# A change to a kernel

A Trainium2 kernel in raw Bass. Each change is traced through the code before it is run; then its result is given, and at the end why.

## The inputs

From the reference program:

~~~python
D_MODEL = 1024
BATCH = 1
SEQ = 512
DEPTH = 1
HG_HEADS = 4
HG_KDIM = 128
HG_VDIM = 128
HG_WIDTH = HG_HEADS * HG_VDIM
HG_FDIM = HG_HEADS * HG_KDIM
HG_CHUNK = 64
ATT_HEADS = 4
ATT_HEAD_DIM = 128
ATT_WIDTH = ATT_HEADS * ATT_HEAD_DIM
IDX_HEADS = 8
IDX_DIM = 64
INDEX_TOPK_MAX = 256
QUERY_BLOCK = 128
D_MIX = HG_WIDTH + ATT_WIDTH
ROPE_THETA = 500000.0
ROPE_FRACTION = 4
D_FF = -(-8 * D_MODEL // (3 * 256)) * 256
N_MOD = 6
EPS = 1e-6
IN_SIZES = (HG_FDIM, HG_FDIM, HG_WIDTH, HG_WIDTH,
            ATT_WIDTH, ATT_WIDTH, ATT_WIDTH,
            IDX_HEADS * IDX_DIM, IDX_DIM, IDX_HEADS)
D_IN = sum(IN_SIZES)
kernel_name = "hymba_hgrn2_dsa_block"
_drawn_inputs = setup_inputs
def setup_inputs(seed: int = 0) -> dict:
    key = jax.random.key(seed)
    ks = jax.random.split(key, 20)
    nrm = lambda k, shape, s: jax.random.normal(k, shape, jnp.float32) * s
    gain = lambda k, shape: 1.0 + 0.02 * jax.random.normal(k, shape, jnp.float32)
    x = nrm(ks[0], (BATCH, SEQ, D_MODEL), 1.0)
    c = nrm(ks[1], (BATCH, D_MODEL), 1.0)
    positions = (jnp.arange(SEQ, dtype=jnp.int32)[None, :]
                 + jax.random.randint(ks[2], (BATCH, 1), 0, 4096, dtype=jnp.int32))
    return {
        "x": x,
        "c": c,
        "positions": positions,
        "w_ada": nrm(ks[3], (DEPTH, D_MODEL, N_MOD * D_MODEL), 0.5 * D_MODEL ** -0.5),
        "b_ada": nrm(ks[4], (DEPTH, N_MOD * D_MODEL), 0.01),
        "norm_pre_mix": gain(ks[5], (DEPTH, D_MODEL)),
        "norm_post_mix": gain(ks[6], (DEPTH, D_MODEL)),
        "norm_pre_ffn": gain(ks[7], (DEPTH, D_MODEL)),
        "norm_post_ffn": gain(ks[8], (DEPTH, D_MODEL)),
        "w_in": nrm(ks[9], (DEPTH, D_MODEL, D_IN), D_MODEL ** -0.5),
        "hgrn_lower_bound": nrm(ks[10], (DEPTH + 1, HG_FDIM), 1.0),
        "hgrn_out_norm": gain(ks[11], (DEPTH, HG_WIDTH)),
        "idx_k_norm_w": gain(ks[12], (DEPTH, IDX_DIM)),
        "idx_k_norm_b": nrm(ks[13], (DEPTH, IDX_DIM), 0.02),
        "w_out": nrm(ks[14], (DEPTH, D_MIX, D_MODEL), D_MIX ** -0.5),
        "w_ffn_in": nrm(ks[15], (DEPTH, D_MODEL, 2 * D_FF), D_MODEL ** -0.5),
        "w_ffn_out": nrm(ks[16], (DEPTH, D_FF, D_MODEL), D_FF ** -0.5),
    }
def setup_inputs(seed=0):
    import zlib
    import numpy as np
    out = dict(_drawn_inputs(seed))
    spreads = {}
    factors = {'b_ada': 3.092,
     'norm_pre_mix': 4.832,
     'norm_post_mix': 8.0,
     'norm_pre_ffn': 22.583,
     'norm_post_ffn': 35.699,
     'hgrn_out_norm': 8.0,
     'idx_k_norm_w': 8.0,
     'idx_k_norm_b': 8.0}
    for name, (base, spread) in spreads.items():
        noise = np.random.default_rng([zlib.crc32(name.encode()), seed]).standard_normal(out[name].shape)
        drawn = base * np.exp(spread * noise) if base else spread * noise
        out[name] = __import__('jax').numpy.asarray(drawn.astype(out[name].dtype))
    for name, factor in factors.items():
        out[name] = (out[name] * factor).astype(out[name].dtype)
    return out
~~~

## The kernel

This version passes the check below. Parts that the changes do not touch are left out, as marked.

~~~python
from contextlib import ExitStack
import numpy as np
import concourse.bass as bass
from concourse import mybir
P = 128
D_MODEL = 1024
SEQ = 512
HG_HEADS = 4
ATT_HEADS = 4
HEAD = 128
IDX_HEADS = 8
IDX_DIM = 64
TOPK = min(256, SEQ // 4)
D_FF = -(-8 * D_MODEL // (3 * 256)) * 256
ROPE_THETA = 500000.0
EPS = 1e-6
KT = D_MODEL // P
TT = SEQ // P
FT = D_FF // P
COL_Q, COL_F, COL_I, COL_G = 0, 512, 1024, 1536
COL_AQ, COL_AK, COL_AV, COL_IQ, COL_IK = 2048, 2560, 3072, 3584, 4096
IK_COLS = IDX_DIM + IDX_HEADS
D_IN = COL_IK + IK_COLS
G_IDX, G_HG, G_ATT, G_OUT, G_FIN, G_FOUT = 0, 5, 21, 33, 41, 85
N_GROUPS = G_FOUT + FT
U_HG, U_ATT, U_OUT, U_FIN, U_FOUT = (1, 1, 1, 2), (5, 5, 5), (9, 9), (13, 13, 9, 6), (24, 24)
LEVELS = 10
ROUNDS = TOPK // 8
NEG = -1e30
TAKEN = -3e38
C_BADA, C_C, C_PRE_MIX, C_POST_MIX, C_PRE_FFN, C_POST_FFN, C_ONORM, C_LB = 0, 48, 56, 64, 72, 80, 88, 92
N_PRM = 100
def build(nc, x, c, positions, w_ada, b_ada, norm_pre_mix, norm_post_mix, norm_pre_ffn, norm_post_ffn, w_in,
          hgrn_lower_bound, hgrn_out_norm, idx_k_norm_w, idx_k_norm_b, w_out, w_ffn_in, w_ffn_out, rope_const, out):
    f32, f32r, u32, i32 = mybir.dt.float32, mybir.dt.float32r, mybir.dt.uint32, mybir.dt.int32
    ALU, ACT = mybir.AluOpType, mybir.ActivationFunctionType
    ds = bass.ds
    ctx = ExitStack()
    with ctx:
        def sb(name, cols, dt=f32, parts=P):
            return ctx.enter_context(nc.sbuf_tensor(name, [parts, cols], dt))
        def sem(name):
            return ctx.enter_context(nc.semaphore(name))
# ... lines 44 to 76 left out
        def part(t, at, n=SEQ):
            return t[:, at:at + n]
# ... lines 79 to 105 left out
        ps = [ctx.enter_context(nc.psum_tensor(f"ps{b}", [P, SEQ], f32)) for b in range(8)]
        const_step, consts = sem("const_step"), sem("consts")
        prm_loaded, x_loaded, pos_loaded = sem("prm_loaded"), sem("x_loaded"), sem("pos_loaded")
        x_again = sem("x_again")
        prm_mm, prm_ok, silu_ok, lbd_ok, lb_ok = sem("prm_mm"), sem("prm_ok"), sem("silu_ok"), sem("lbd_ok"), sem("lb_ok")
        small = sem("small")
        ada_loaded = [sem(f"ada_loaded{s}") for s in range(2)]
        ada_used, mod_ok, scale_ok = sem("ada_used"), sem("mod_ok"), sem("scale_ok")
        w_loaded = [sem(f"w_loaded{s}") for s in range(4)]
        hi_ok, lo_ok, group_done = sem("hi_ok"), sem("lo_ok"), sem("group_done")
        acc_free = [sem(f"acc_free{b}") for b in range(2)]
        ang_step, sin_ok = sem("ang_step"), sem("sin_ok")
        ss_ok, ln_ok, rstd_ok, xn_ok = sem("ss_ok"), sem("ln_ok"), sem("rstd_ok"), sem("xn_ok")
        xt_mm, h32_ok, hhi_ok, hlo_ok = sem("xt_mm"), sem("h32_ok"), sem("hhi_ok"), sem("hlo_ok")
        idx_raw, idx_swap, idx_t, idx_ok = sem("idx_raw"), sem("idx_swap"), sem("idx_t"), sem("idx_ok")
        ikm_mm, ikc_ok, iksq_ok, ikv_mm, ikln, ikr_ok = (sem(n) for n in (
            "ikm_mm", "ikc_ok", "iksq_ok", "ikv_mm", "ikln", "ikr_ok"))
        ikn_step, ikn_ok, ikd_mm, ik_ok, wt_mm, wt_ok = (sem(n) for n in (
            "ikn_step", "ikn_ok", "ikd_mm", "ik_ok", "wt_mm", "wt_ok"))
        sc_mm, sc_relu, sc_acc, causal_ok = sem("sc_mm"), sem("sc_relu"), sem("sc_acc"), sem("causal_ok")
        top_max, top_rep, bias_ok = sem("top_max"), sem("top_rep"), sem("bias_ok")
        f_sig, f_ok, hp_ok, q_ok, i_raw, iv_mm, iv_ok, g_ok, gs_ok = (sem(n) for n in (
            "f_sig", "f_ok", "hp_ok", "q_ok", "i_raw", "iv_mm", "iv_ok", "g_ok", "gs_ok"))
        lvl_ready, lvl_mm, lvl_out, tot_ok = sem("lvl_ready"), sem("lvl_mm"), sem("lvl_out"), sem("tot_ok")
        o_mm, osq_ok, oss_mm, oln_ok, ors_ok, on_ok, hg_out = (sem(n) for n in (
            "o_mm", "osq_ok", "oss_mm", "oln_ok", "ors_ok", "on_ok", "hg_out"))
        a_raw, a_swap, a_t, a_rope, v_mm, v_ok = (sem(n) for n in ("a_raw", "a_swap", "a_t", "a_rope", "v_mm", "v_ok"))
        lg_mm, lg_ok, nm_ok, exp_ok, ri_ok, p_ok, pt_mm, pt_ok, pv_mm, att_out = (sem(n) for n in (
            "lg_mm", "lg_ok", "nm_ok", "exp_ok", "ri_ok", "p_ok", "pt_mm", "pt_ok", "pv_mm", "att_out"))
        gc_ok, diag_ok, gate_mm, gate_ok = sem("gc_ok"), sem("diag_ok"), sem("gate_mm"), sem("gate_ok")
        xs_hi, xs_ok = sem("xs_hi"), sem("xs_ok")
        ysq_ok, yss_ok, yln_ok, yrs_ok, yt_ok, res_ok = (sem(n) for n in (
            "ysq_ok", "yss_ok", "yln_ok", "yrs_ok", "yt_ok", "res_ok"))
        silu_done, act_ok = [sem(f"silu_done{v}") for v in range(2)], [sem(f"act_ok{v}") for v in range(2)]
        stored = sem("stored")
        block = ctx.enter_context(nc.Block())
        def idx_slot(n):
            return (n + 3) % 4, (1 if n == 4 else 0)
        @block.sync
        def _(sp):
            rows = [(C_BADA, b_ada, 48), (C_C, c, 8), (C_PRE_MIX, norm_pre_mix, 8), (C_POST_MIX, norm_post_mix, 8),
                    (C_PRE_FFN, norm_pre_ffn, 8), (C_POST_FFN, norm_post_ffn, 8), (C_ONORM, hgrn_out_norm, 4)]
            for at, src, n in rows:
                sp.dma_start(prm_rows[at:at + n, :], src.rearrange("o (n p) -> (o n) p", p=P)).then_inc(prm_loaded, 16)
            sp.dma_start(prm_rows[C_LB:C_LB + 8, :],
                         hgrn_lower_bound.rearrange("o (n p) -> (o n) p", p=P)).then_inc(prm_loaded, 16)
            for t in range(TT):
                sp.dma_start(xr[:, t * D_MODEL:(t + 1) * D_MODEL], x[0, t * P:(t + 1) * P, :]).then_inc(x_loaded, 16)
            def load_ada(cc, slot, wait=None):
                if wait is not None:
                    sp.wait_ge(ada_used, wait)
                sp.dma_start(adaw[slot][:, :].rearrange("p (k n) -> p k n", k=KT),
                             w_ada[0].rearrange("(k p) n -> p k n", p=P)[:, :, ds(cc * 256, 256)]
                             ).then_inc(ada_loaded[slot], 16)
            load_ada(0, 0)
            load_ada(1, 1)
            sp.dma_start(pos_i[:, :].bitcast(i32), positions.broadcast_to([P, SEQ])).then_inc(pos_loaded, 16)
            sp.dma_start(rc[:, :], rope_const).then_inc(pos_loaded, 16)
            sp.dma_start(knorm[0:IDX_DIM, 0:1], idx_k_norm_w.rearrange("o p -> p o")).then_inc(pos_loaded, 16)
            sp.dma_start(knorm[0:IDX_DIM, 1:2], idx_k_norm_b.rearrange("o p -> p o")).then_inc(pos_loaded, 16)
            with sp.Fori(1, 4) as i:
                load_ada(2 * i, 0, 2 * i - 1)
                load_ada(2 * i + 1, 1, 2 * i)
            def load_cols(src, col, n, slot):
                sp.dma_start(w_raw[slot][:, 0:KT * n].rearrange("p (k n) -> p k n", k=KT),
                             src[0].rearrange("(k p) n -> p k n", p=P)[:, :, ds(col, n)]).then_inc(w_loaded[slot], 16)
            def load_rows(src, k, slot):
                sp.dma_start(w_raw[slot][:, :], src[0][ds(k * P, P), :]).then_inc(w_loaded[slot], 16)
            for n in range(5):
                if n == 4:
                    sp.wait_ge(lo_ok, 1)
                    load_cols(w_in, COL_IK, IK_COLS, 3)
                else:
                    load_cols(w_in, COL_IQ + n * P, P, idx_slot(n)[0])
            hg_cols = (COL_F, COL_Q, COL_I, COL_G)
            def load_hg(h, j):
                sp.wait_ge(lo_ok, h * 4 + (j + 2))
                load_cols(w_in, h * P + hg_cols[j], P, j)
            def load_att(h, j):
                sp.wait_ge(lo_ok, h * 3 + (19 + j))
                load_cols(w_in, h * P + (COL_AQ, COL_AK, COL_AV)[j], P, j)
            def hg_pass(h, last):
                load_ada(h * 4 + 8, 0, h * 4 + 7)
                load_ada(h * 4 + 9, 1, h * 4 + 8)
                load_hg(h, 2)
                load_hg(h, 3)
                for j in range(2):
                    if last:
                        load_att(0, j)
                    else:
                        load_hg(h + 1, j)
                load_ada(h * 4 + 10, 0, h * 4 + 9)
                load_ada(h * 4 + 11, 1, h * 4 + 10)
            load_hg(0, 0)
            load_hg(0, 1)
            with sp.Fori(0, HG_HEADS - 1) as h:
                hg_pass(h, False)
            hg_pass(HG_HEADS - 1, True)
            load_att(0, 2)
            with sp.Fori(1, ATT_HEADS) as h:
                for j in range(3):
                    load_att(h, j)
            with sp.Fori(0, 4) as i:
                for u in range(2):
                    sp.wait_ge(lo_ok, i * 2 + (32 + u))
                    load_rows(w_out, i * 2 + u, u)
            sp.wait_ge(att_out, ATT_HEADS)
            for t in range(TT):
                sp.dma_start(xr[:, t * D_MODEL:(t + 1) * D_MODEL], x[0, t * P:(t + 1) * P, :]).then_inc(x_again, 16)
            with sp.Fori(0, FT // 2) as i:
                for u, (tile, half) in enumerate(((0, 0), (0, 1), (1, 0), (1, 1))):
                    sp.wait_ge(lo_ok, i * 4 + (40 + min(u, 1)))
                    load_cols(w_ffn_in, i * 256 + (half * D_FF + tile * P), P, u)
            with sp.Fori(0, FT // 2) as i:
                for u in range(2):
                    sp.wait_ge(lo_ok, i * 2 + (84 + u))
                    load_rows(w_ffn_out, i * 2 + u, u)
            for t in range(TT):
                sp.wait_ge(res_ok, 8 + 2 * (t + 1))
                sp.dma_start(out[0, t * P:(t + 1) * P, :], xr[:, t * D_MODEL:(t + 1) * D_MODEL]).then_inc(stored, 16)
            sp.wait_ge(stored, 16 * TT)
        @block.gpsimd
        def _(pool):
            steps = [0]
            def step(ins):
                steps[0] += 1
                ins.then_inc(const_step, 1)
                pool.wait_ge(const_step, steps[0])
            step(pool.memset(ones[:, :], 1.0))
            step(pool.memset(eps[:, :], EPS))
            step(pool.affine_select(out=ident[:, :], in_=ones[:, :], compare_op=ALU.is_equal, fill=0.0, base=0,
                                    pattern=[[-1, P]], channel_multiplier=1))
            for half in range(2):
                step(pool.tensor_copy(dup[0:IDX_DIM, half * IDX_DIM:(half + 1) * IDX_DIM],
                                      ident[0:IDX_DIM, 0:IDX_DIM]))
            step(pool.memset(swap_head[:, :], 0.0))
            for lo in range(2):
                step(pool.affine_select(out=swap_head[:, 16 * lo:16 * lo + 16], in_=swap_head[:, 16 * lo:16 * lo + 16],
                                        compare_op=ALU.not_equal, fill=1.0, base=0 if lo else -16,
                                        pattern=[[-1, 16]], channel_multiplier=1))
            step(pool.memset(swap_idx[:, :], 0.0))
            for lo in range(2):
                v = swap_idx[:, :].rearrange("p (b n) -> p b n", b=2)[:, :, 8 * lo:8 * lo + 8]
                step(pool.affine_select(out=v, in_=v, compare_op=ALU.not_equal, fill=1.0, base=0 if lo else -8,
                                        pattern=[[-IDX_DIM, 2], [-1, 8]], channel_multiplier=1))
            step(pool.memset(bias_t[0], 0.0))
            step(pool.affine_select(out=bias_t[0], in_=bias_t[0], compare_op=ALU.is_ge, fill=NEG, base=0,
                                    pattern=[[-1, P]], channel_multiplier=1))
            for n in range(7):
                h, nb = 1 << n, P >> (n + 1)
                m = masks[:, n * P:(n + 1) * P]
                v = m.rearrange("p (b two h) -> p b two h", b=nb, two=2)
                step(pool.memset(m, 1.0))
                step(pool.memset(v[:, :, 0, :], 0.0))
                step(pool.affine_select(out=m, in_=m, compare_op=ALU.is_ge, fill=0.0, base=0,
                                        pattern=[[-2 * h, nb], [0, 2 * h]], channel_multiplier=1))
                step(pool.affine_select(out=m, in_=m, compare_op=ALU.is_ge, fill=0.0, base=h - 1,
                                        pattern=[[2 * h, nb], [0, 2 * h]], channel_multiplier=-1))
            pool.memset(top8[:, :], 0.0).then_inc(consts, 1)
            def split_lo(g, slot, n=1024):
                pool.wait_ge(hi_ok, g + 1)
                pool.tensor_tensor(w_lo[slot][:, 0:n], w_raw[slot][:, 0:n], w_hi[slot][:, 0:n].bitcast(f32),
                                   ALU.subtract).then_inc(lo_ok, 1)
            for n in range(5):
                split_lo(n, idx_slot(n)[0], KT * IK_COLS if n == 4 else 1024)
            with pool.Fori(0, HG_HEADS) as h:
                for j in range(4):
                    split_lo(h * 4 + (G_HG + j), j)
            with pool.Fori(0, ATT_HEADS) as h:
                for j in range(3):
                    split_lo(h * 3 + (G_ATT + j), j)
            with pool.Fori(0, 4) as i:
                for u in range(2):
                    split_lo(i * 2 + (G_OUT + u), u)
            with pool.Fori(0, FT // 2) as i:
                for u in range(4):
                    split_lo(i * 4 + (G_FIN + u), u)
            with pool.Fori(0, FT // 2) as i:
                for u in range(2):
                    split_lo(i * 2 + (G_FOUT + u), u)
        @block.scalar
        def _(sc):
            def split_hi(slot, use, free, n=1024):
                sc.wait_ge(w_loaded[slot], use * 16 + 16)
                if free is not None:
                    sc.wait_ge(group_done, free)
                sc.activation(w_hi[slot][:, 0:n], w_raw[slot][:, 0:n], ACT.Copy).then_inc(hi_ok, 1)
# ... lines 293 to 300 left out
            def row_stats(seen):
                for t in range(TT):
                    if seen == 0:
                        sc.wait_ge(x_loaded, 16 * TT)
                    else:
                        sc.wait_ge(res_ok, 2 * (t + 1))
# ... lines 307 to 315 left out
            def norm_hi(seen):
                for k in range(KT):
                    sc.wait_ge(h32_ok, KT * seen + k + 1)
                    sc.activation(h_hi[:, k * SEQ:(k + 1) * SEQ], h32[k % 2], ACT.Copy).then_inc(hhi_ok, 1)
            sc.wait_ge(consts, 1)
            row_stats(0)
            split_hi(3, 0, None)
# ... lines 323 to 380 left out
            with sc.Fori(0, ATT_HEADS) as h:
                for j, dst in enumerate((aq, ak, av)):
                    sc.wait_ge(group_done, h * 3 + (G_ATT + j + 1))
                    sc.activation(dst, ps[(1, 0, 1)[j]][:, :], ACT.Copy).then_inc(a_raw, 1)
                    if j == 0:
                        split_hi(2, h + U_ATT[2], h * 3 + 21)
# ... lines 387 to 390 left out
                def put_pt(t):
                    sc.wait_ge(pt_mm, h * 4 + (t + 1))
                    sc.activation(pt.rearrange("p (s t) -> p s t", s=TT)[:, 0:t + 1, t * P:(t + 1) * P],
                                  ps[4 + t % 2][:, 0:P * (t + 1)].rearrange("p (s t) -> p s t", s=t + 1),
                                  ACT.Copy).then_inc(pt_ok, 1)
# ... lines 396 to 407 left out
            def row_phase(i, prefetch, g0, uses):
                for u in range(2):
                    if prefetch:
                        split_hi(u, i + (uses[u] + 1), i * 2 + (g0 + u + 1))
            def y_stats(seen):
                for b in range(8):
                    sc.wait_ge(group_done, (G_FIN, N_GROUPS)[seen])
                    if b or seen:
                        sc.wait_ge(ysq_ok, 8 * seen + b)
                    sc.activation(junk[:, 0:SEQ], ps[b][:, :], ACT.Square,
                                  accum_out=ss[:, 8 + b:9 + b]).then_inc(ysq_ok, 1)
                sc.wait_ge(yss_ok, seen + 1)
                sc.activation(rstd[:, 4:8], ss[:, 4:8], ACT.Ln, scale=1.0 / D_MODEL, bias=eps[:, :]).then_inc(yln_ok, 1)
                sc.wait_ge(yln_ok, seen + 1)
                sc.activation(rstd[:, 4:8], rstd[:, 4:8], ACT.Exp, scale=-0.5).then_inc(yrs_ok, 1)
            with sc.Fori(0, 3) as i:
                row_phase(i, True, G_OUT, U_OUT)
            split_hi(0, U_FIN[0], G_OUT + 7)
            split_hi(1, U_FIN[1], G_OUT + 8)
            y_stats(0)
            row_stats(1)
            norm_hi(1)
            with sc.Fori(0, FT // 2) as i:
                for u in range(4):
                    if u % 2 == 0:
                        sc.wait_ge(group_done, i * 4 + (G_FIN + u + 1))
                        sc.activation(silu_g[u // 2], ps[u][:, :], ACT.Silu).then_inc(silu_done[u // 2], 1)
                    if u < 2:
                        split_hi(u + 2, i + U_FIN[u + 2], i * 4 + (G_FIN + u - 1))
                    else:
                        split_hi(u - 2, i + (U_FIN[u - 2] + 1), i * 4 + (G_FIN + u - 1))
            nc.scalar.preload_act_table_set("natural_log_exp_and_others")
            with sc.Fori(0, FT // 2 - 1) as i:
                row_phase(i, True, G_FOUT, U_FOUT)
            y_stats(1)
        @block.vector
        def _(ve):
            V = nc.vector
            ve.wait_ge(prm_mm, 1)
            V.tensor_copy(prm[:, :], ps[6][:, 0:N_PRM]).then_inc(prm_ok, 1)
            ve.wait_ge(prm_ok, 1)
            V.tensor_tensor(lb_diff[:, :], prm[:, C_LB:C_LB + 4], prm[:, C_LB + 4:C_LB + 8],
                            ALU.subtract).then_inc(lbd_ok, 1)
            hpv = hg_par[:, :].rearrange("p (h n) -> p h n", n=3)
            V.tensor_copy(hpv[:, :, 2], prm[:, C_ONORM:C_ONORM + 4])
            ve.wait_ge(lb_ok, 1)
            V.tensor_scalar(hpv[:, :, 0], hpv[:, :, 1], -1.0, 1.0, ALU.mult, ALU.add).then_inc(small, 1)
            two_pi = 2 * np.pi
            c1 = float(np.float32(6.28125))
            c2 = float(np.float32(np.round((two_pi - c1) * 2 ** 20) / 2 ** 20))
            c3 = float(np.float32(two_pi - c1 - c2))
            steps = [0]
            def astep(ins):
                steps[0] += 1
                ins.then_inc(ang_step, 1)
                ve.wait_ge(ang_step, steps[0])
            ve.wait_ge(pos_loaded, 64)
            pos = q_f
            astep(V.tensor_copy(pos, pos_i[:, :].bitcast(i32)))
            for kind in range(2):
                a, turns = ang[2 * kind + 1], ang[2 * kind]
                astep(V.tensor_scalar(a, pos, rc[:, 2 * kind:2 * kind + 1], None, ALU.mult))
                astep(V.tensor_scalar(turns, a, float(1 / two_pi), None, ALU.mult))
                astep(V.tensor_scalar(turns, turns, float(1.5 * 2 ** 23), None, ALU.add))
                astep(V.tensor_scalar(turns, turns, float(1.5 * 2 ** 23), None, ALU.subtract))
                for piece in (c1, c2, c3):
                    astep(V.scalar_tensor_tensor(out=a, in0=turns, scalar=-piece, in1=a, op0=ALU.mult, op1=ALU.add))
                astep(V.tensor_scalar(turns, a, float(np.pi / 2), None, ALU.add))
                astep(V.tensor_scalar(k_b, turns, float(np.pi), -two_pi, ALU.is_gt, ALU.mult))
                astep(V.tensor_tensor(turns, turns, k_b, ALU.add))
                astep(V.tensor_scalar(turns, turns, 3.1415925, -3.1415925, ALU.min, ALU.max))
                astep(V.tensor_scalar(a, a, rc[:, 2 * kind + 1:2 * kind + 2], None, ALU.mult))
                astep(V.tensor_scalar(a, a, 3.1415925, -3.1415925, ALU.min, ALU.max))
            def norm(seen, shift_at, scale_cols):
                ve.wait_ge(rstd_ok, seen + 1)
# ... lines 483 to 485 left out
                if seen == 0:
                    ve.wait_ge(ada_used, 8)
                    V.tensor_tensor(mod[:, 0:16], ps[7][:, 0:16], prm[:, 0:16], ALU.add).then_inc(mod_ok, 1)
                    ve.wait_ge(mod_ok, 1)
# ... lines 490 to 505 left out
            def rotate(dst, partner, cos, sin, n, t1, t2):
                V.tensor_tensor(t1, dst, cos, ALU.mult)
                V.tensor_tensor(t2, partner, sin, ALU.mult).then_inc(idx_t, 1)
                ve.wait_ge(idx_t, n + 1)
                V.tensor_tensor(dst, t1, t2, ALU.add).then_inc(idx_ok, 1)
# ... lines 511 to 521 left out
            ve.wait_ge(ikc_ok, 1)
            V.tensor_tensor(r_tmp[kd, :], r_tmp[kd, :], relu[1][kd, :], ALU.mult).then_inc(ikn_step, 1)
            ve.wait_ge(ikn_step, 1)
            V.tensor_scalar(r_tmp[kd, :], r_tmp[kd, :], knorm[kd, 0:1], knorm[kd, 1:2], ALU.mult,
                            ALU.add).then_inc(ikn_ok, 1)
            ve.wait_ge(idx_swap, 5)
            ve.wait_ge(ikn_ok, 1)
            rotate(r_tmp[kd, :], ps[6][kd, :], cos_i[kd, :], sin_i[kd, :], 4, r_tmp2[kd, :], relu[0][kd, :])
            ve.wait_ge(wt_ok, 1)
            n = 0
            for t in range(1, TT):
                for h in range(IDX_HEADS):
                    ve.wait_ge(sc_relu, n + 1)
                    w = w_tok[:, t * IDX_HEADS + h:t * IDX_HEADS + h + 1]
                    r = relu[n % 2][:, 0:P * (t + 1)]
                    if h == 0:
                        V.tensor_scalar(sc_t[t], r, w, None, ALU.mult).then_inc(sc_acc, 1)
                    else:
                        ve.wait_ge(sc_acc, n)
                        V.scalar_tensor_tensor(out=sc_t[t], in0=r, scalar=w, in1=sc_t[t], op0=ALU.mult,
                                               op1=ALU.add).then_inc(sc_acc, 1)
                    n += 1
                ve.wait_ge(sc_acc, n)
                V.tensor_tensor(sc_t[t][:, t * P:(t + 1) * P], sc_t[t][:, t * P:(t + 1) * P], bias_t[0],
                                ALU.add).then_inc(causal_ok, 1)
            ve.wait_ge(causal_ok, TT - 1)
            with ve.Fori(0, HG_HEADS) as h:
                def top_round(r, t):
                    n = h * 12 + (3 * r + t)
                    V.max(top8[:, 8 * (t - 1):8 * t], sc_t[t]).then_inc(top_max, 1)
                    ve.wait_ge(top_max, n)
                    V.match_replace(out=sc_t[t], in_to_replace=top8[:, 8 * (t - 1):8 * t], in_values=sc_t[t],
                                    imm_value=TAKEN).then_inc(top_rep, 1)
                    ve.wait_ge(top_rep, n)
                V.tensor_copy(hp[:, :], hg_par[:, ds(h * 3, 3)]).then_inc(hp_ok, 1)
                ve.wait_ge(f_sig, h + 1)
                ve.wait_ge(hp_ok, h + 1)
                V.tensor_scalar(f_, f_, hp[:, 0:1], hp[:, 1:2], ALU.mult, ALU.add).then_inc(f_ok, 1)
                ve.wait_ge(f_ok, h + 1)
                V.tensor_scalar(k_b, f_, -1.0, 1.0, ALU.mult, ALU.add)
                ve.wait_ge(q_ok, h + 1)
                V.scalar_tensor_tensor(out=q_f, in0=q_raw, scalar=float(HEAD ** -0.5), in1=q_sig, op0=ALU.mult,
                                       op1=ALU.mult).then_inc(lvl_ready, 1)
                t_off = 0
                src = f_
                for st in range(LEVELS):
                    half = 0 if st == 0 else 1 << (st - 1)
                    ve.wait_ge(lvl_mm, h * LEVELS + (st + 1))
                    if st == 0:
                        V.tensor_tensor(q_f, q_f, f_, ALU.mult).then_inc(lvl_ready, 1)
                    elif st < LEVELS - 1:
                        nb = SEQ // (2 * half)
                        qv = q_f.rearrange("p (b two h) -> p b two h", two=2, h=half)
                        kv = k_b.rearrange("p (b two h) -> p b two h", two=2, h=half)
                        tv = src.rearrange("p (b two) -> p b two", two=2)
                        if st > 1:
                            ve.wait_ge(tot_ok, h * 8 + (st - 1))
                        V.tensor_tensor(qv[:, :, 1, :], qv[:, :, 1, :],
                                        tv[:, :, 0:1].to_broadcast([P, nb, half]), ALU.mult)
                        V.tensor_tensor(kv[:, :, 0, :], kv[:, :, 0, :],
                                        tv[:, :, 1:2].to_broadcast([P, nb, half]), ALU.mult).then_inc(lvl_ready, 1)
                        nxt = tot[:, t_off:t_off + nb]
                        V.tensor_tensor(nxt, tv[:, :, 0], tv[:, :, 1], ALU.mult).then_inc(tot_ok, 1)
                        src, t_off = nxt, t_off + nb
                    pv = ps[2 + st % 2][:, :].rearrange("p (c t) -> p c t", c=TT)
                    if st == 0:
                        V.tensor_tensor(at_diag, pv, ident[:, None, :].to_broadcast([P, TT, P]),
                                        ALU.mult).then_inc(lvl_out, 1)
                    elif st < 8:
                        m = masks[:, None, (st - 1) * P:st * P].bitcast(u32).to_broadcast([P, TT, P])
                        ve.wait_ge(lvl_out, h * LEVELS + st)
                        V.copy_predicated(at_diag, m, pv).then_inc(lvl_out, 1)
                    elif st == 8:
                        V.tensor_copy(att_hg[:, P:2 * P], ps[2][:, 0:P])
                        V.tensor_copy(att_hg[:, 2 * SEQ + 3 * P:3 * SEQ], ps[2][:, P:2 * P]).then_inc(lvl_out, 1)
                    else:
                        V.tensor_copy(att_hg[:, 0:2 * SEQ].rearrange("p (c t) -> p c t", c=2)[:, :, 2 * P:4 * P],
                                      ps[3][:, :].rearrange("p (c t) -> p c t", c=2)).then_inc(lvl_out, 1)
                    for n in ((0, 1), (2,), (3, 4), (5,), (6, 7), (8,), (9,), (10,), (11,), ())[st]:
                        top_round(n // 3, n % 3 + 1)
                ve.wait_ge(g_ok, h + 1)
                V.tensor_tensor(g_sig, g_raw, g_sig, ALU.mult).then_inc(gs_ok, 1)
                ve.wait_ge(ada_used, h * 4 + 12)
                V.tensor_tensor(mod[:, ds(h * 8 + 16, 8)], ps[5][:, 0:8], prm[:, ds(h * 8 + 16, 8)],
                                ALU.add).then_inc(mod_ok, 1)
                ve.wait_ge(ors_ok, h + 1)
                V.tensor_tensor(o_n, ps[7][:, :], o_rstd, ALU.mult).then_inc(on_ok, 1)
                ve.wait_ge(on_ok, h + 1)
                ve.wait_ge(gs_ok, h + 1)
                V.scalar_tensor_tensor(out=mix[:, ds(h * SEQ, SEQ)], in0=o_n, scalar=hp[:, 2:3], in1=g_sig,
                                       op0=ALU.mult, op1=ALU.mult).then_inc(hg_out, 1)
                ve.wait_ge(hg_out, h + 1)
            for t in range(1, TT):
                V.tensor_scalar(bias_t[t], sc_t[t], TAKEN / 2, NEG, ALU.is_gt, ALU.mult).then_inc(bias_ok, 1)
            ve.wait_ge(bias_ok, TT - 1)
            ve.wait_ge(mod_ok, 5)
            V.scalar_tensor_tensor(out=scale_ffn[:, :], in0=mod[:, 32:40], scalar=1.0,
                                   in1=prm[:, C_PRE_FFN:C_PRE_FFN + KT], op0=ALU.add, op1=ALU.mult).then_inc(scale_ok, 1)
            V.tensor_tensor(gate_cols[:, 0:KT], mod[:, 16:24], prm[:, C_POST_MIX:C_POST_MIX + KT], ALU.mult)
            V.tensor_tensor(gate_cols[:, KT:2 * KT], mod[:, 40:48], prm[:, C_POST_FFN:C_POST_FFN + KT],
                            ALU.mult).then_inc(gc_ok, 1)
            ve.wait_ge(gc_ok, 1)
            ve.wait_ge(hg_out, HG_HEADS)
            for n in range(2 * KT):
                V.tensor_scalar(diag[:, n * P:(n + 1) * P], ident[:, :], gate_cols[:, n:n + 1], None,
                                ALU.mult).then_inc(diag_ok, 1)
            with ve.Fori(0, ATT_HEADS) as h:
                rot = slice(0, 32)
                for n, dst in enumerate((aq, ak)):
                    ve.wait_ge(a_swap, h * 2 + (n + 1))
                    if n:
                        ve.wait_ge(a_rope, h * 2 + n)
                    V.tensor_tensor(o_sq[rot, :], dst[rot, :], cos_h[rot, :], ALU.mult)
                    V.tensor_tensor(o_rstd[rot, :], ps[6][rot, :], sin_h[rot, :], ALU.mult).then_inc(a_t, 1)
                    ve.wait_ge(a_t, h * 2 + (n + 1))
                    V.tensor_tensor(dst[rot, :], o_sq[rot, :], o_rstd[rot, :], ALU.add).then_inc(a_rope, 1)
                def normalise(t):
                    ve.wait_ge(exp_ok, h * 4 + (t + 1))
                    V.reciprocal(ri[:, t:t + 1], rs[:, t:t + 1]).then_inc(ri_ok, 1)
                    ve.wait_ge(ri_ok, h * 4 + (t + 1))
                    V.tensor_scalar(probs[t], probs[t], ri[:, t:t + 1], None, ALU.mult).then_inc(p_ok, 1)
                for t in range(TT):
                    ve.wait_ge(lg_mm, h * 4 + (t + 1))
                    V.tensor_tensor_reduce(out=probs[t], in0=ps[2 + t % 2][:, 0:P * (t + 1)], in1=bias_t[t], scale=1.0,
                                           scalar=TAKEN, op0=ALU.add, op1=ALU.max,
                                           accum_out=mx[:, t:t + 1]).then_inc(lg_ok, 1)
                    ve.wait_ge(lg_ok, h * 4 + (t + 1))
                    V.tensor_scalar(nmx[:, t:t + 1], mx[:, t:t + 1], float(-HEAD ** -0.5), None,
                                    ALU.mult).then_inc(nm_ok, 1)
                    if t:
                        normalise(t - 1)
                normalise(TT - 1)
                ve.wait_ge(pv_mm, h * 4 + 4)
                V.tensor_copy(mix[:, ds(h * SEQ + HG_HEADS * SEQ, SEQ)], ps[7][:, :]).then_inc(att_out, 1)
            def split_x(src, k, slot, free):
                n = slot * SEQ
                ve.wait_ge(group_done, free)
                V.tensor_copy(h_hi[:, n:n + SEQ], src[:, ds(k * SEQ, SEQ)]).then_inc(xs_hi, 1)
                return n
            def split_x_lo(src, k, slot, count):
                n = slot * SEQ
                ve.wait_ge(xs_hi, count)
                V.tensor_tensor(h_lo[:, n:n + SEQ], src[:, ds(k * SEQ, SEQ)], h_hi[:, n:n + SEQ].bitcast(f32),
                                ALU.subtract).then_inc(xs_ok, 1)
            def post_norm(seen, gate):
                ve.wait_ge(ysq_ok, 8 * seen + 8)
                V.tensor_tensor(ss[:, 4:8], ss[:, 8:16].rearrange("p (t two) -> p t two", two=2)[:, :, 0],
                                ss[:, 8:16].rearrange("p (t two) -> p t two", two=2)[:, :, 1],
                                ALU.add).then_inc(yss_ok, 1)
                ve.wait_ge(yrs_ok, seen + 1)
                for b in range(8):
                    n = 8 * seen + b
                    if n >= 2:
# ... lines 675 to 707 left out
        def _(te):
            mm = nc.tensor.matmul
            def feature_group(g, slot, bank, rows=P, ks=range(KT), wait=True):
                if wait:
                    te.wait_ge(lo_ok, g + 1)
                last = None
                for k in ks:
                    wh = w_hi[slot][:, k * rows:(k + 1) * rows]
                    wl = w_lo[slot][:, k * rows:(k + 1) * rows]
                    hh, hl = h_hi[:, k * SEQ:(k + 1) * SEQ], h_lo[:, k * SEQ:(k + 1) * SEQ]
                    for n, (a, b) in enumerate(((wh, hh), (wh, hl), (wl, hh))):
                        last = mm(ps[bank][0:rows, :], a, b, start=(k == 0 and n == 0), stop=(k == KT - 1 and n == 2))
                if KT - 1 in ks:
                    last.then_inc(group_done, 1)
            def row_group(g, slot, first, last_one, count):
                te.wait_ge(lo_ok, g + 1)
                te.wait_ge(xs_ok, count)
                for t in range(TT):
                    at = slot * SEQ + t * P
                    xh, xl = h_hi[:, at:at + P], h_lo[:, at:at + P]
                    for b in range(2):
                        wh, wl = (w[slot][:, b * SEQ:(b + 1) * SEQ] for w in (w_hi, w_lo))
                        for n, (a, w) in enumerate(((xh, wh), (xh, wl), (xl, wh))):
                            last = mm(ps[2 * t + b][:, :], a, w, start=(first and n == 0), stop=(last_one and n == 2))
                last.then_inc(group_done, 1)
                return last
            te.wait_ge(prm_loaded, 16 * 8)
            te.wait_ge(consts, 1)
            nc.tensor.transpose(ps[6][:, 0:N_PRM], prm_rows[0:N_PRM, :], ident[0:N_PRM, 0:N_PRM]).then_inc(prm_mm, 1)
            te.wait_ge(silu_ok, 1)
            def ada_chunk(slot, use, bank, col):
                te.wait_ge(ada_loaded[slot], use * 16 + 16)
                w = adaw[slot][:, :].rearrange("p (k n) -> p k n", k=KT)
                for v in range(2):
                    for k in range(KT):
                        last = mm(ps[bank][:, ds(col + v, 1)], w[:, k, v * P:(v + 1) * P], silu_c[:, k:k + 1],
                                  start=(k == 0), stop=(k == KT - 1))
                last.then_inc(ada_used, 1)
            with te.Fori(0, 4) as i:
                ada_chunk(0, i, 7, i * 4)
                ada_chunk(1, i, 7, i * 4 + 2)
            def transpose_x(seen):
                te.wait_ge(xn_ok, TT * (seen + 1))
                for k in range(KT):
                    n = KT * seen + k
                    if k >= 2:
                        te.wait_ge(h32_ok, n - 1)
                    for t in range(TT):
                        last = nc.tensor.transpose(ps[2 + k % 2][:, t * P:(t + 1) * P],
                                                   xn[:, t * D_MODEL + k * P:t * D_MODEL + (k + 1) * P], ident[:, :])
                    last.then_inc(xt_mm, 1)
            transpose_x(0)
            def idx_partner(n):
                te.wait_ge(acc_free[n % 2], n // 2 + 1)
                if n:
                    te.wait_ge(idx_ok, n)
                mm(ps[6][:, :], swap_idx[:, :], iq[:, n * SEQ:(n + 1) * SEQ], start=True,
                   stop=True).then_inc(idx_swap, 1)
# ... lines 766 to 798 left out
            with te.Fori(0, HG_HEADS) as h:
                g = h * 4 + G_HG
                def level(st):
                    te.wait_ge(lvl_ready, h * LEVELS + (st + 1))
                    if st >= 2:
                        te.wait_ge(lvl_out, h * LEVELS + (st - 1))
                    bank = ps[2 + st % 2]
                    if st < 8:
                        for t in range(TT):
                            tt = slice(t * P, (t + 1) * P)
                            last = mm(bank[:, tt], k_b[:, tt], q_f[:, tt], start=True, stop=True)
                    elif st == 8:
                        for b in range(2):
                            last = mm(bank[:, b * P:(b + 1) * P], k_b[:, 2 * b * P:(2 * b + 1) * P],
# ... lines 813 to 822 left out
                level(0)
                feature_group(g + 2, 2, 1, ks=range(4, 8), wait=False)
                level(1)
                te.wait_ge(q_ok, h + 1)
                feature_group(g + 3, 3, 0, ks=range(0, 4))
                level(2)
                feature_group(g + 3, 3, 0, ks=range(4, 8), wait=False)
                te.wait_ge(i_raw, h + 1)
                for t in range(TT):
                    last = nc.tensor.transpose(ps[6][:, t * P:(t + 1) * P], i_t[:, t * P:(t + 1) * P], ident[:, :])
                last.then_inc(iv_mm, 1)
                level(3)
                for cc in range(4):
                    ada_chunk(cc % 2, h * 2 + (4 + cc // 2), 5, 2 * cc)
                    level(4 + cc)
                level(8)
                level(9)
                te.wait_ge(iv_ok, h + 1)
                te.wait_ge(lvl_out, h * LEVELS + LEVELS)
                for s in range(TT):
                    last = mm(ps[7][:, s * P:SEQ], i_tok[:, s * P:(s + 1) * P], att_hg[:, s * SEQ + s * P:(s + 1) * SEQ],
                              start=(s == 0), stop=(s == TT - 1))
                last.then_inc(o_mm, 1)
                te.wait_ge(osq_ok, h + 1)
                mm(ps[6][:, :], ones[:, :], o_sq, start=True, stop=True).then_inc(oss_mm, 1)
                te.wait_ge(g_ok, h + 1)
            te.wait_ge(hg_out, HG_HEADS)
            with te.Fori(0, ATT_HEADS) as h:
                g = h * 3 + G_ATT
                def partner(n, src):
                    te.wait_ge(a_raw, h * 3 + (n + 1))
                    if n:
                        te.wait_ge(a_rope, h * 2 + n)
                    mm(ps[6][0:32, :], swap_head[:, :], src[0:32, :], start=True, stop=True).then_inc(a_swap, 1)
                def logits(t):
                    if t >= 2:
                        te.wait_ge(lg_ok, h * 4 + (t - 1))
                    mm(ps[2 + t % 2][:, 0:P * (t + 1)], aq[:, t * P:(t + 1) * P], ak[:, 0:P * (t + 1)], start=True,
                       stop=True).then_inc(lg_mm, 1)
                feature_group(g, 0, 1)
                feature_group(g + 1, 1, 0)
                partner(0, aq)
                feature_group(g + 2, 2, 1, ks=range(0, 4))
                partner(1, ak)
                feature_group(g + 2, 2, 1, ks=range(4, 8), wait=False)
                te.wait_ge(a_rope, h * 2 + 2)
                logits(0)
                logits(1)
                te.wait_ge(a_raw, h * 3 + 3)
                for t in range(TT):
                    last = nc.tensor.transpose(ps[6][:, t * P:(t + 1) * P], av[:, t * P:(t + 1) * P], ident[:, :])
                last.then_inc(v_mm, 1)
                logits(2)
                logits(3)
                for t in range(TT):
                    te.wait_ge(p_ok, h * 4 + (t + 1))
                    if t >= 2:
                        te.wait_ge(pt_ok, h * 4 + (t - 1))
                    for s in range(t + 1):
                        last = nc.tensor.transpose(ps[4 + t % 2][:, s * P:(s + 1) * P], probs[t][:, s * P:(s + 1) * P],
                                                   ident[:, :])
                    last.then_inc(pt_mm, 1)
                te.wait_ge(v_ok, h + 1)
                for t in range(TT):
# ... lines 887 to 897 left out
            def out_pass(i, first, last_one, g0, c0):
                for u in range(2):
                    last = row_group(i * 2 + (g0 + u), u, first and u == 0, last_one and u == 1, i * 2 + (c0 + u + 1))
# ... lines 901 to 907 left out
            def fin_pass(i, first):
                for u in range(4):
                    if not first:
                        te.wait_ge(act_ok[u // 2], i)
                    feature_group(i * 4 + (G_FIN + u), u, u)
# ... lines 913 to 921 left out
_INS = ["x", "c", "positions", "w_ada", "b_ada", "norm_pre_mix", "norm_post_mix", "norm_pre_ffn", "norm_post_ffn",
        "w_in", "hgrn_lower_bound", "hgrn_out_norm", "idx_k_norm_w", "idx_k_norm_b", "w_out", "w_ffn_in", "w_ffn_out"]
def rope_constants():
    rc = np.zeros((P, 4), np.float32)
    rc[:, 1] = rc[:, 3] = 1.0
    for at, dim in ((0, HEAD), (2, IDX_DIM)):
        half = dim // 8
        freq = (np.float32(ROPE_THETA) ** (-np.arange(half, dtype=np.float32) / np.float32(half))).astype(np.float32)
        for start in range(0, P, dim):
            for j in range(half):
                rc[start + j, at:at + 2] = freq[j], -1.0
                rc[start + half + j, at:at + 2] = freq[j], 1.0
    return rc
def kernel(**inputs):
# ... lines 936 to 941 left out
    for name, a in given.items():
        arrays[f"in_{name}"] = a
        args.append(nc.dram_tensor(f"in_{name}", a.shape, mybir.dt.from_np(a.dtype), kind="ExternalInput").ap())
    out = nc.dram_tensor("out_0", (1, SEQ, D_MODEL), mybir.dt.float32, kind="ExternalOutput").ap()
# ... lines 946 to 949 left out
~~~

## The check

Each version is built for the chip and then run in the instruction-level simulator with its race detector on. The run must end, and the outputs must be finite and agree with the reference within bounds. A version can fail by a data race, a semaphore race, a deadlock, NaN or inf, wrong values, a read of memory that it has not written, or a refusal by the build. The simulator fills memory that was never written with NaN and refuses most reads of bytes that still belong to an earlier tile.

## Change 1, to the kernel above

~~~diff
--- before.py
+++ after.py
@@ -143,6 +143,10 @@
             return (n + 3) % 4, (1 if n == 4 else 0)
         @block.sync
         def _(sp):
+            def wait_apart(s, value):
+                value = sp.snap(value)
+                sp.wait_ge(x_loaded, 16)
+                sp.wait_ge(s, value)
             rows = [(C_BADA, b_ada, 48), (C_C, c, 8), (C_PRE_MIX, norm_pre_mix, 8), (C_POST_MIX, norm_post_mix, 8),
                     (C_PRE_FFN, norm_pre_ffn, 8), (C_POST_FFN, norm_post_ffn, 8), (C_ONORM, hgrn_out_norm, 4)]
             for at, src, n in rows:
@@ -153,7 +157,7 @@
                 sp.dma_start(xr[:, t * D_MODEL:(t + 1) * D_MODEL], x[0, t * P:(t + 1) * P, :]).then_inc(x_loaded, 16)
             def load_ada(cc, slot, wait=None):
                 if wait is not None:
-                    sp.wait_ge(ada_used, wait)
+                    wait_apart(ada_used, wait)
                 sp.dma_start(adaw[slot][:, :].rearrange("p (k n) -> p k n", k=KT),
                              w_ada[0].rearrange("(k p) n -> p k n", p=P)[:, :, ds(cc * 256, 256)]
                              ).then_inc(ada_loaded[slot], 16)
@@ -179,10 +183,10 @@
                     load_cols(w_in, COL_IQ + n * P, P, idx_slot(n)[0])
             hg_cols = (COL_F, COL_Q, COL_I, COL_G)
             def load_hg(h, j):
-                sp.wait_ge(lo_ok, h * 4 + (j + 2))
+                wait_apart(lo_ok, h * 4 + (j + 2))
                 load_cols(w_in, h * P + hg_cols[j], P, j)
             def load_att(h, j):
-                sp.wait_ge(lo_ok, h * 3 + (19 + j))
+                wait_apart(lo_ok, h * 3 + (19 + j))
                 load_cols(w_in, h * P + (COL_AQ, COL_AK, COL_AV)[j], P, j)
             def hg_pass(h, last):
                 load_ada(h * 4 + 8, 0, h * 4 + 7)
@@ -207,18 +211,18 @@
                     load_att(h, j)
             with sp.Fori(0, 4) as i:
                 for u in range(2):
-                    sp.wait_ge(lo_ok, i * 2 + (32 + u))
+                    wait_apart(lo_ok, i * 2 + (32 + u))
                     load_rows(w_out, i * 2 + u, u)
             sp.wait_ge(att_out, ATT_HEADS)
             for t in range(TT):
                 sp.dma_start(xr[:, t * D_MODEL:(t + 1) * D_MODEL], x[0, t * P:(t + 1) * P, :]).then_inc(x_again, 16)
             with sp.Fori(0, FT // 2) as i:
                 for u, (tile, half) in enumerate(((0, 0), (0, 1), (1, 0), (1, 1))):
-                    sp.wait_ge(lo_ok, i * 4 + (40 + min(u, 1)))
+                    wait_apart(lo_ok, i * 4 + (40 + min(u, 1)))
                     load_cols(w_ffn_in, i * 256 + (half * D_FF + tile * P), P, u)
             with sp.Fori(0, FT // 2) as i:
                 for u in range(2):
-                    sp.wait_ge(lo_ok, i * 2 + (84 + u))
+                    wait_apart(lo_ok, i * 2 + (84 + u))
                     load_rows(w_ffn_out, i * 2 + u, u)
             for t in range(TT):
                 sp.wait_ge(res_ok, 8 + 2 * (t + 1))
@@ -443,6 +447,10 @@
         @block.vector
         def _(ve):
             V = nc.vector
+            def wait_apart(s, value):
+                value = ve.snap(value)
+                ve.wait_ge(prm_ok, 1)
+                ve.wait_ge(s, value)
             ve.wait_ge(prm_mm, 1)
             V.tensor_copy(prm[:, :], ps[6][:, 0:N_PRM]).then_inc(prm_ok, 1)
             ve.wait_ge(prm_ok, 1)
@@ -549,10 +557,10 @@
                 def top_round(r, t):
                     n = h * 12 + (3 * r + t)
                     V.max(top8[:, 8 * (t - 1):8 * t], sc_t[t]).then_inc(top_max, 1)
-                    ve.wait_ge(top_max, n)
+                    wait_apart(top_max, n)
                     V.match_replace(out=sc_t[t], in_to_replace=top8[:, 8 * (t - 1):8 * t], in_values=sc_t[t],
                                     imm_value=TAKEN).then_inc(top_rep, 1)
-                    ve.wait_ge(top_rep, n)
+                    wait_apart(top_rep, n)
                 V.tensor_copy(hp[:, :], hg_par[:, ds(h * 3, 3)]).then_inc(hp_ok, 1)
                 ve.wait_ge(f_sig, h + 1)
                 ve.wait_ge(hp_ok, h + 1)
@@ -589,7 +597,7 @@
                                         ALU.mult).then_inc(lvl_out, 1)
                     elif st < 8:
                         m = masks[:, None, (st - 1) * P:st * P].bitcast(u32).to_broadcast([P, TT, P])
-                        ve.wait_ge(lvl_out, h * LEVELS + st)
+                        wait_apart(lvl_out, h * LEVELS + st)
                         V.copy_predicated(at_diag, m, pv).then_inc(lvl_out, 1)
                     elif st == 8:
                         V.tensor_copy(att_hg[:, P:2 * P], ps[2][:, 0:P])
@@ -641,7 +649,7 @@
                     ve.wait_ge(ri_ok, h * 4 + (t + 1))
                     V.tensor_scalar(probs[t], probs[t], ri[:, t:t + 1], None, ALU.mult).then_inc(p_ok, 1)
                 for t in range(TT):
-                    ve.wait_ge(lg_mm, h * 4 + (t + 1))
+                    wait_apart(lg_mm, h * 4 + (t + 1))
                     V.tensor_tensor_reduce(out=probs[t], in0=ps[2 + t % 2][:, 0:P * (t + 1)], in1=bias_t[t], scale=1.0,
                                            scalar=TAKEN, op0=ALU.add, op1=ALU.max,
                                            accum_out=mx[:, t:t + 1]).then_inc(lg_ok, 1)
@@ -850,9 +858,11 @@
             with te.Fori(0, ATT_HEADS) as h:
                 g = h * 3 + G_ATT
                 def partner(n, src):
-                    te.wait_ge(a_raw, h * 3 + (n + 1))
+                    raw, read = te.snap(h * 3 + (n + 1)), te.snap(h * 2 + n)
+                    te.wait_ge(consts, 1)
+                    te.wait_ge(a_raw, raw)
                     if n:
-                        te.wait_ge(a_rope, h * 2 + n)
+                        te.wait_ge(a_rope, read)
                     mm(ps[6][0:32, :], swap_head[:, :], src[0:32, :], start=True, stop=True).then_inc(a_swap, 1)
                 def logits(t):
                     if t >= 2:
~~~

### Trace

1. Hunks in order.
   - Sync helper `wait_apart`: snaps the threshold, waits `x_loaded` at 16, then waits the old semaphore.
   - `load_ada`: its `ada_used` wait goes through the helper (buffers `adaw[0..1]`).
   - `load_hg`, `load_att`: their `lo_ok` waits go through it (`w_raw` slots 0 to 3).
   - The `w_out`, `w_ffn_in` and `w_ffn_out` loops: the same for `lo_ok`.
   - Vector helper: snap, wait `prm_ok` at 1, then the old wait.
   - `top_round`: `top_max` and `top_rep` waits (`top8`, `sc_t`).
   - `copy_predicated`: `lvl_out` wait (`at_diag`, banks 2 and 3).
   - Attention: `lg_mm` wait (banks 2 and 3, `probs`).
   - Tensor `partner`: two snaps, wait `consts` at 1, then `a_raw` and `a_rope` (bank 6).
   No shape, operand or increment changes.

2. Are the old thresholds kept? In `load_ada` the loop runs i = 1 to 3. At i = 1 the values are `2 * i - 1` = 1 and `2 * i` = 2; at i = 2 they are 3 and 4; at i = 3 they are 5 and 6. In `hg_pass`, h = 0 gives 7, 8, 9, 10 and h = 3 gives 19, 20, 21, 22. Chunk cc reuses a slot last read by chunk cc - 2, so it needs `ada_used` at cc - 1; for chunk 8 that is 7. The helper passes `value` through, and the final `sp.wait_ge(s, value)` still stands before the DMA.

3. Are the `lo_ok` thresholds kept? `load_hg(0, 0)` waits for 2, `load_hg(3, 3)` for 17. `load_att(0, 0)` waits for 19, `load_att(3, 2)` for 30. The later loops start at 32, 40 and 84, as printed before the change. For `w_ffn_in` at i = 0 the values are 40, 41, 41, 41 and at i = 10 they are 80, 81, 81, 81, with FT = 22. Nothing is weakened in any `w_raw` reuse.

4. Could the snapped value go stale across a trip? The snap is inside the loop body, before both waits, and reads that trip's h or i. Bass needs a snap to turn a register into a value, so a per-trip snap is the right form. Some arguments are Python integers: `hg_pass(HG_HEADS - 1, True)` gives h = 3, and `load_att(0, 2)` gives 21. Whether `snap` takes a plain integer is not stated, so no failure can be claimed from it.

5. Vector helper: is `prm_ok` a sound extra wait? Its visible increment is `V.tensor_copy(prm[:, :], ps[6][:, 0:N_PRM]).then_inc(prm_ok, 1)`, and the same engine has already waited for 1 right after it. There is one increment of 1, so only that increment can meet 1. The wait adds no cycle.

6. `top_round` values: h = 0, r = 0, t = 1 gives n = 1; h = 0, r = 3, t = 3 gives 12; h = 3, r = 3, t = 3 gives 48. Each `V.max` is followed by its `top_max` wait before the `match_replace`, and that by its `top_rep` wait. The Trainium skill, on VectorE, says that the pipeline drain does not make a same-engine read-after-write safe, so a wait or an explicit drain is needed between `V.max` and its `match_replace`, and the `top_max` wait remains there. At st = 1 the `lvl_out` wait is h*10 + 1, at st = 7 it is h*10 + 7; both are unchanged. `lg_mm` runs from 1 to 16.

7. Do many snaps exhaust registers? One HGRN trip snaps 24 times for the 12 rounds and 7 times for the masks, 31 in all. The old waits also carried loop expressions that Bass lowers to registers. How long a snapped value holds a register is not given. This is a possible build risk, but no line shows a limit being crossed.

8. Tensor `partner`: n = 0 snaps h*3 + 1 and h*2; n = 1 snaps h*3 + 2 and h*2 + 1. For h = 3 these are 10, 6, 11, 7. With n = 0 `read` is unused. `consts` has one printed increment, on the `top8` memset, and TensorE waited for it before its first transpose. The `a_raw` and `a_rope` waits remain in front of the `mm` into bank 6, so that hunk is harmless.

9. Sync helper: is `x_loaded` at 16 a sound extra wait? The increments come from
   `sp.dma_start(xr[:, t * D_MODEL:...], x[0, ...]).then_inc(x_loaded, 16)`
   for t = 0 to 3: four DMAs on one semaphore, total 64, with no wait between them. The printed consumer waits for the total: `sc.wait_ge(x_loaded, 16 * TT)`, that is 64. The new wait asks for 16 while all four may be in flight.

10. Which increments can bring it to 16? The Trainium skill, on DMA, says that a DMA's 16 is a sum of contributions from engines that finish independently, that completion is not FIFO per issuing engine, and that two in-flight DMAs sharing one semaphore can fill each other's count. So 16 can be reached by t = 0 alone, by another tile, or by a mixture. Issue order on the Sync queue does not choose one.

11. Is Sync already ordered after all four by then? Before the first call, Sync issues the parameter rows, x, two ada chunks and four position DMAs, and the printed lines hold no Sync wait. The first call is `load_ada(2 * i, 0, 2 * i - 1)` at i = 1. Its `x_loaded` wait comes before `ada_used`, and even `ada_used` at 1 follows from the ada path, not from x. Nothing closes the suspicion there: the wait is intermediate on a count with unordered increments.

12. Does it damage data? `x_loaded` at 16 is not what guards any read of `xr`; ScalarE still waits for 64. The values would come out right, and 16 is always reached, so there is no hang. The fault is a wait that several increments can meet, which the race detector is there to report. The parameter, position and store counts are waited for only at their totals (128, 64, 64), which fits with such intermediate waits being avoided.

13. Weighing. Thresholds, buffers and banks stay sound, and the vector and tensor helpers wait on single, already seen increments. The Sync helper at i = 1 waits for 16 of an unordered 64, and that is met early on every schedule. Register use and integer snaps stay open as build risks without a deciding line. The forecast is a semaphore race on `x_loaded`; doubt remains over whether the detector treats same-queue DMAs as ordered.

Verdict before the run: it fails with a semaphore race (chance of passing: 33 in 100).

### Result

The version failed with a semaphore race.

~~~text
SemaphoreRace: SP (I-3324) waits for semaphore $103 x_loaded >= 16, which can be met by SP (I-60) (incremented it to 16) and also by SP (I-63) (incremented it to 64): on hardware the wait may pass after either.
~~~

## Trying a fix

Steps 9 to 11 found this fault. SP (I-3324) is the helper's wait for x_loaded >= 16; I-60 and I-63, likely the x loads t = 0 and t = 3, reach 16 and 64. The repair tried here is to wait for the total.

~~~diff
--- before.py
+++ after.py
@@ -146,5 +146,5 @@
             def wait_apart(s, value):
                 value = sp.snap(value)
-                sp.wait_ge(x_loaded, 16)
+                sp.wait_ge(x_loaded, 16 * TT)
                 sp.wait_ge(s, value)
             rows = [(C_BADA, b_ada, 48), (C_C, c, 8), (C_PRE_MIX, norm_pre_mix, 8), (C_POST_MIX, norm_post_mix, 8),
~~~

With TT = 4 the helper waits for 64, the sum of all four x loads, so no single load or mixture of fewer can meet it. ScalarE already waits for that total. All four loads are issued before the first helper call and depend on no later Sync work, so no cycle arises. The extra waits on prm_ok and consts have one printed increment each. The remaining doubt is a second fault in the snapped thresholds that the early stop hid. Chance of passing: 88 in 100.

The patched version passed the check.

The pass confirms that a wait for all 64 is free of the race and that neither the snapped thresholds nor the other added waits hid a second fault; it was not run on a chip. The patch cures the fault and keeps the whole change. Sync cannot issue the third ada chunk until every x load has landed, although that chunk does not read x. Whether this is a new order is not shown: TensorE waits for `silu_ok` before its first ada chunk, and the increment of `silu_ok` is in left-out lines. If ScalarE makes it after `row_stats(0)`, then `ada_used` at 1 already came after all four loads.

## Why change 1 failed

For a wait for at least a count of DMA increments that the waiting engine is not yet ordered after, an uncounted increment is safe only if it is ordered after the wait or after the increments that were counted. The Trainium skill's page on DMA gives the ground: completion is not FIFO per issuing engine. Before the change the one printed wait on these loads was ScalarE's `sc.wait_ge(x_loaded, 16 * TT)`, which left no increment uncounted.

By the code a chip's data would not be harmed: the partial wait guards no read of `xr`, ScalarE still waits for 64, 16 is always reached, and each helper's real wait on `s` follows. Not run on a chip.

The trace in hindsight. The forecast was right, and for the right cause. Steps 9 and 10 decided it and hold, and so does the order of the waits in step 11. The clause in step 11 that `ada_used` at 1 does not follow from x rests on left-out lines, namely the increment of `silu_ok`; the race does not depend on it, because the `x_loaded` wait comes first. The words "met early on every schedule" in step 13 are unsupported as well: 16 is always reached, but nothing printed bounds when. Step 12 rightly found no damage to data.

The message settles the doubt in step 13: for this wait, the increments of these x loads on one queue are not taken as ordered. Since the run reached the simulator, the integer snaps (step 4) and the register use (step 7) did not stop the build, and the patched version passed with both in place. Sole-increment claims in steps 5 and 8 rest on the printed lines only.

To carry over. When a change adds a wait on a semaphore that several DMAs increment without being ordered among themselves, check that its threshold is the full total of those that are not ordered after the wait; unless the waiting engine is already ordered after increments that meet it, a smaller value is a race even if the wait guards nothing.
